# A change to a kernel

A Trainium2 kernel in raw Bass. Each change is traced through the code before it is run; then its result is given, and at the end why.

## The inputs

From the reference program:

~~~python
D_MODEL = 1024
BATCH = 1
SEQ = 256
DEPTH = 4
CHUNK = 64
N_MIXERS = 3
HEAD_DIM = 64
N_HEADS = D_MODEL // HEAD_DIM
D_FF = -(-8 * D_MODEL // (3 * 256)) * 256
RMS_EPS = 1e-6
ROPE_THETA = 10000.0
RW_DECAY_LORA = max(32, int(round(1.8 * D_MODEL ** 0.5 / 32)) * 32)
RW_AAA_LORA = max(32, int(round(1.8 * D_MODEL ** 0.5 / 32)) * 32)
RW_MV_LORA = max(32, int(round(1.3 * D_MODEL ** 0.5 / 32)) * 32)
RW_GATE_LORA = max(32, int(round(0.6 * D_MODEL ** 0.8 / 32)) * 32)
RW_GN_EPS = HEAD_DIM * 1e-5
SB_QBLOCK = 128
DS_TOPK_MAX = 256
DS_IDX_HEADS = 8
DS_IDX_DIM = 64
DS_QBLOCK = CHUNK
DS_IN_WIDTH = 3 * D_MODEL + DS_IDX_HEADS * DS_IDX_DIM + DS_IDX_DIM + DS_IDX_HEADS
N_RWKV = (DEPTH + 2) // 3
N_SB = (DEPTH + 1) // 3
N_DSA = DEPTH // 3
DEPTH_2 = 2
GRID_W = 64
CTX_LEN = 256
EPS = 1e-6
N_MOD = 9
D_FF_2 = 2816
CONV_A_W = 256
CONV_A_K = 3
SGU_W = 256
SGU_GROUPS = 4
SGU_GROUP_W = SGU_W // SGU_GROUPS
CHUNK_2 = 128
DA_HEADS = 4
DA_HEAD_DIM = 64
CONF_W = 256
def setup_inputs(seed=0):
    out = dict(first_inputs(seed))
    for name, value in second_inputs(seed + 1).items():
        if name != "x":
            out[name + "_2"] = value
    return out
def setup_inputs(seed=0):
    import zlib
    import numpy as np
    out = dict(_drawn_inputs(seed))
    spreads = {}
    factors = {'norm_mix': 3.098,
     'norm_ffn': 3.861,
     'rw_w1': 8.0,
     'rw_w2': 8.0,
     'rw_a0': 3.478,
     'rw_v0': 8.0,
     'rw_v1': 3.573,
     'rw_v2': 3.525,
     'rw_k_k': 5.325,
     'rw_k_a': 3.224,
     'rw_ln_w': 7.197,
     'rw_ln_b': 7.513,
     'ds_q_norm': 8.0,
     'ds_k_norm': 8.0,
     'norm_g_2': 4.588,
     'sgu_b_2': 56.1,
     'lam_p_2': 3.077,
     'subln_g_2': 200.0,
     'conf_db_2': 64.0,
     'conf_ln_g_2': 200.0,
     'conf_ln_b_2': 200.0,
     'final_g_2': 23.686}
    for name, (base, spread) in spreads.items():
        noise = np.random.default_rng([zlib.crc32(name.encode()), seed]).standard_normal(out[name].shape)
        drawn = base * np.exp(spread * noise) if base else spread * noise
        out[name] = jnp.asarray(drawn.astype(out[name].dtype))
    for name, factor in factors.items():
        out[name] = (out[name] * factor).astype(out[name].dtype)
    return out
~~~

## The kernel

This version passes the check below. Parts that the changes do not touch are left out, as marked.

~~~python
from contextlib import ExitStack, contextmanager
import numpy as np
import concourse.bass as bass
import concourse.mybir as mybir
F32 = mybir.dt.float32
F32R = mybir.dt.float32r
ACT = mybir.ActivationFunctionType
ALU = mybir.AluOpType
AX_X = mybir.AxisListType.X
P = 128
S = 256
TT = S // P
D = 1024
C = D // P
H = 16
DH = 64
# ... lines 17 to 19 left out
CHUNK = 64
NCH = S // CHUNK
# ... lines 22 to 30 left out
RING = 4
# ... lines 32 to 57 left out
    def after(self, eng, sem, n=1):
        have = self.at(eng, sem) + n
        self.start(eng, sem, have)
        if (sem, name_of(eng)) in self.turns:
            i, per = self.turns[sem, name_of(eng)]
            assert have > 0
            return i * per + have
        return have if have > 0 else None
# ... lines 66 to 72 left out
        for sem, k in per.items():
# ... lines 74 to 84 left out
        self.tiles = TT if tokens_out else 1 + max(p[4] for p in panels)
# ... lines 86 to 93 left out
    return Projection(name, C, [(w, 0, 0, 1, 0, operand)], by_chunk=True)
# ... lines 95 to 133 left out
    for lv in range(6):
# ... lines 135 to 139 left out
    at, cols, n = {}, [], 0
    for name, a in parts.items():
        a = np.asarray(a, np.float32)
        at[name] = (n, a.shape[1])
# ... lines 144 to 147 left out
    rows, at, n = [], {}, 0
# ... lines 149 to 151 left out
        at[name] = n
# ... lines 153 to 156 left out
    rows, at, n = [], {}, 0
    for name, k in (("conv_a_w_2", CA_K * D2), ("conf_dw_2", CF_K * D2), ("conf_db_2", D2),
                    ("conf_ln_g_2", D2), ("conf_ln_b_2", D2)):
        at[name] = n
# ... lines 161 to 163 left out
def build(nc, a, out, CONST_AT):
# ... lines 165 to 168 left out
    ADA_GROUPS = N_MOD * D // ADA_N
    ADA_FIRST = ADA_GROUPS - 4 * NCH
    ADA_SETS = 3
    with ExitStack() as ctx:
        place = [-(-nc.sbuf_base // 64) * 64]
        def sb(name, cols, dt=F32, at=None):
            off = place[0] if at is None else at
            t = nc.alloc_sbuf_tensor_at(name, [P, cols], dt, offset=off)
            if at is None:
                place[0] += -(-cols * 4 // 64) * 64
            return t
        def sem(name):
            return ctx.enter_context(nc.semaphore(name))
        def v3(t, n=S):
            return t[:, :].rearrange("p (c t) -> p c t", t=n)
# ... lines 184 to 190 left out
        CTX = sb("CTX", C * S)
# ... lines 192 to 207 left out
        W = []
# ... lines 209 to 215 left out
        SQSUM, SQLAST = (sb(f"sq{k}", S, at=w_at[5] + (C // 2 + k) * S * 4) for k in range(2))
# ... lines 217 to 224 left out
        bank = [ctx.enter_context(nc.psum_tensor(f"bank{i}", [P, 512], F32)) for i in range(8)]
        def const(name):
            o, n = CONST_AT[name]
            return cst[:, o:o + n]
        VEC_v, VEC2_v = v3(VEC, AW)[:, :, AW - NV:AW], v3(VEC2, NV2)
# ... lines 230 to 234 left out
        after, repeat = counts.after, counts.repeat
# ... lines 236 to 277 left out
        dve_step = sem("dve_step")
        act_step = sem("act_step")
        out_landed = sem("out_landed")
        head_in = sem("head_in")
# ... lines 282 to 296 left out
        gram_ready = sem("gram_ready")
        turned_ready = sem("turned_ready")
        turned_taken = sem("turned_taken")
        gram_taken = sem("gram_taken")
        inv_half = sem("inv_half")
        inv_half_taken = sem("inv_half_taken")
        inv_off = sem("inv_off")
        inv_taken = sem("inv_taken")
        rhs_ready = sem("rhs_ready")
        rhs_taken = sem("rhs_taken")
        sol_ready = sem("sol_ready")
# ... lines 308 to 313 stand in the diff
        exps_ready = sem("exps_ready")
        later_in = sem("later_in")
        later_ready = sem("later_ready")
        logit_ready = sem("logit_ready")
        att_ready = sem("att_ready")
        heads_out = sem("heads_out")
# ... lines 320 to 363 left out
        AH_v, AL_v = v3(AH, AW), v3(AL)
        A = (AH_v[:, :, 0:S], AL_v)
        A_SHIFTED = (AH_v[:, :, 0:S + 2], AL_v)
        OUT = (v3(OUTH), v3(OUTL))
        HID = (v3(HH), v3(HL))
        BR = (v3(BRH), v3(BRL))
# ... lines 370 to 381 left out
        for layer in range(DEPTH):
            if layer % 3 == 0:
                for j, n in enumerate("rkv"):
# ... lines 385 to 388 left out
            elif layer % 3 == 1:
                for j, n in enumerate("qkv"):
                    plan(dense(f"sb.{n}", a["sb_w_qkv"][0], j * D, D, A, tokens_out=n == "v"))
                plan(dense("sb.out", a["sb_w_out"][0], 0, D, OUT))
            else:
                plan(dense("ds.qi", a["ds_w_in"][0], 3 * D, IDX_H * DH, A))
# ... lines 395 to 442 left out
        def steps_of(eng, g, per, step, peel=False, last_straight=False):
            full = g.steps // g.body
            first = 1 if peel or any(counts.at(eng, x) < 0 for x in per) else 0
            last = full - (1 if last_straight else 0)
            for s in range(first * g.body):
                step(s, s % g.body)
            if last - first > 1:
                with repeat(eng, last - first, per) as i:
                    for j in range(g.body):
                        step((i + first) * g.body + j, j)
                begin = last * g.body
# ... lines 454 to 472 left out
        def sp_direct(sp, name):
# ... lines 474 to 476 left out
            before = sum(x.n_panels for x in order[:order.index(g)] if not x.direct)
            for rnd in range(ADA_GROUPS):
                if rnd == 1:
                    sp.wait_ge(panels_done, before)
                for j in range(RING):
# ... lines 482 to 486 left out
                    dst, landed = ada_slot(rnd, j)
# ... lines 488 to 490 left out
        def sp_panels(sp, name):
# ... lines 492 to 494 left out
            def step(s, j):
                for k in range(g.pps):
                    slot = (g.p0 + j * g.pps + k) % RING
                    if behind_direct and isinstance(s, int) and s * g.pps + k < RING:
                        last = int(order[at - 1].name[3:]) * ADA_GROUPS * RING + RING * (ADA_GROUPS - ADA_SETS)
                        sp.wait_ge(direct_used, last + s * g.pps + k + 1)
# ... lines 501 to 516 left out
        def act_round(act, g, q):
            slot, n = (g.p0 + q) % RING, g.panels[q % g.pps][3] * g.width
            act.wait_ge(raw_landed[slot], after(act, raw_landed[slot], 16))
            act.activation(whi[slot][:, 0:n], raw[slot][:, 0:n], ACT.Copy).then_inc(hi_ready, 1)
# ... lines 521 to 615 left out
        SCALED, SQUARE = bank[5][:, 0:S], bank[5][:, S:2 * S]
        def chunks_until(own, s):
            return s if own or s == 0 else s + 1
        def act_high_parts(act, name, until):
            f = FFN[name]
            for c in range(high_made[0], until):
# ... lines 622 to 626 left out
                if f.gain is None:
                    dst, made = (SQLAST[:, :], last_square) if c == C - 1 else (SQUARE, hi_part)
                    act.activation(dst, xc, ACT.Square).then_inc(made, 1)
# ... lines 630 to 633 left out
                act.activation(AH_v[:, c, 0:S], xc, ACT.Copy, scale=f.gain(c)).then_inc(hi_part, 1)
# ... lines 635 to 746 left out
        def dve_tiles(dve, name, take, per=None, by_hand=False):
# ... lines 748 to 755 left out
        def take_copy(dve, dst, scale=None):
# ... lines 757 to 763 left out
        def take_tokens(dve, dst):
            def take(s, j, banks):
                for tt in range(TT):
                    dve.tensor_copy(dst[:, tt, bass.ds(s * S, S)], banks[tt][:, 0:S]).then_inc(bank_free, 1)
# ... lines 768 to 777 left out
        def split(dve, src, dst=None):
# ... lines 779 to 785 left out
        def act_norm(act, x, h=None, shift=None):
# ... lines 787 to 792 left out
            for c in range(C):
# ... lines 794 to 797 left out
                else:
                    act.activation(o, i, ACT.Copy).then_inc(hi_part, 1)
# ... lines 800 to 804 left out
        def dve_norm(dve, x, gain, h, shift=None, to_operand=True):
# ... lines 806 to 808 left out
            def rest(c):
                o = slice(c * S, (c + 1) * S)
# ... lines 811 to 817 left out
            for c in range(C):
                o = slice(c * S, (c + 1) * S)
# ... lines 820 to 846 left out
        def act_ffn(act, name):
# ... lines 848 to 862 left out
            def gate(s, j, k):
# ... lines 864 to 866 left out
                if k == 1:
                    act.wait_ge(gate_ready, after(act, gate_ready))
                    g_in = bank[6][:, (j % 2) * S:(j % 2 + 1) * S]
                    if f.shift is None:
# ... lines 871 to 876 left out
        def pe_norm_sums(pe):
            for k, (t, made) in enumerate(((SQSUM, partial_squares), (SQLAST, last_square))):
# ... lines 879 to 899 left out
        def dve_ffn(dve, name):
# ... lines 901 to 912 left out
            def step(s, j):
# ... lines 914 to 916 left out
                if f.shift is not None:
# ... lines 918 to 920 left out
                if f.shift is not None:
# ... lines 922 to 925 left out
                if f.shift is None:
# ... lines 927 to 939 left out
        def pe_heads(pe, mat, src, chunks=C, first=4, ready=head_in):
# ... lines 941 to 946 left out
        def dve_heads(dve, take, chunks=C, first=4):
            for c in range(0, chunks, 2):
                dve.wait_ge(head_sums, after(dve, head_sums))
                n = min(2, chunks - c) * S
                op = take(slice(c * S, c * S + n), bank[first + c // 2][:, 0:n])
# ... lines 952 to 957 left out
        log_probe = sb("log_probe", 1)
        LAM = sb("LAM", 8)
        RW_H, RW_D, RW_XA, RW_XB, RW_R, RW_K, RW_A, RW_CUM, RW_G = W[0], W[1], W[2], CTX, W[3], W[4], W[6], W[7], W[8]
        RW_T, KEPT = W[8], LAM
        RW_Q, RW_P, RW_B, RW_C, RW_Y, RW_BONUS = W[3], W[0], W[1], W[4], W[6], W[2]
# ... lines 963 to 969 stand in the diff
        KK_MIN = 1e-24
        HALF = [slice(h * Q4 // 2, (h + 1) * Q4 // 2) for h in range(2)]
        INV_BANKS = [(bank[0], bank[1], bank[2]), (bank[3], bank[4], bank[6])]
        OUT_BANKS, STATE_BANKS = (bank[5], bank[4]), (bank[2], bank[6])
        ADA_BANK = bank[7]
# ... lines 975 to 981 left out
        both = [sb(f"both{l}", N_MOD * C * 2) for l in range(D2)]
# ... lines 983 to 1022 left out
        def pe_lora_out(pe, part, act_known=False):
# ... lines 1024 to 1027 left out
            for t in range(C):
                if t >= len(banks):
                    pe.wait_ge(lora_taken, after(pe, lora_taken))
                o, cols = banks[t % len(banks)][:, 0:S], slice(t * P, (t + 1) * P)
# ... lines 1032 to 1044 left out
        def act_lora_mid(act, part):
# ... lines 1046 to 1049 left out
            elif name == "a":
                op = act.activation(lora_wa[64:128, :], bank[4][64:128, 0:S], ACT.Copy)
            elif name == "v":
                op = act.activation(lora_gv[32:64, :], bank[4][32:64, 0:S], ACT.Copy)
# ... lines 1054 to 1057 left out
        def act_lora_out(act, part, j):
            name = part[0]
            dst = {"w": RW_CUM, "a": RW_A, "v": RW_XA, "g": RW_G}[name]
            banks = lora_banks(name)
            for t in range(C):
                act.wait_ge(lora_out, after(act, lora_out))
                o, i = dst[:, t * S:(t + 1) * S], banks[t % len(banks)][:, 0:S]
                if name == "g":
                    op = act.activation(o, i, ACT.Copy)
# ... lines 1067 to 1076 left out
        def act_entry(act, layer):
# ... lines 1078 to 1083 left out
            def high(c):
                act.wait_ge(mixed_ready, after(act, mixed_ready))
                act.activation(AH_v[:, c, 0:S], rw_mixed(c), ACT.Copy).then_inc(hi_part, 1)
            for c in range(C):
# ... lines 1088 to 1090 left out
                act.activation(RW_H[:, c * S:(c + 1) * S], rw_h(c), ACT.Copy).then_inc(h_copied, 1)
# ... lines 1092 to 1098 left out
        def pe_entry(pe, layer):
# ... lines 1100 to 1106 left out
            for k in range(C):
# ... lines 1108 to 1110 left out
                for t in range(C):
                    ps = bank[t // 2][:, (t % 2) * S:(t % 2 + 1) * S]
                    wh, wl = (w[slot][:, t * P:(t + 1) * P] for w in (whi, wlo))
                    for n, (w, o) in enumerate(((wh, oh), (wh, ol), (wl, oh))):
# ... lines 1115 to 1156 left out
        def act_rwkv(act, layer):
# ... lines 1158 to 1169 left out
            for c in range(C):
                cs, scale = slice(c * S, (c + 1) * S), vec("rw_k_k", j, c)
                act.activation(RW_P[:, cs], RW_K[:, cs], ACT.Copy, scale=scale)
                op = act.activation(RW_B[:, cs], RW_K[:, cs], ACT.Square, scale=scale)
# ... lines 1174 to 1179 left out
            for c in range(C):
                cs = slice(c * S, (c + 1) * S)
# ... lines 1182 to 1189 left out
            act.wait_ge(exp_ready, after(act, exp_ready))
            act.activation(RW_CUM[:, :], RW_CUM[:, :], ACT.Exp, scale=-DECAY).then_inc(exp_ready, 1)
            act.wait_ge(exp_ready, after(act, exp_ready))
            for s in range(4, C):
                tile(s)
            act_ada_rows(act, bank[0], ADA_FIRST)
# ... lines 1196 to 1206 stand in the diff
                        act.activation(IT[:, h], banks[0][:, h], ACT.Copy).then_inc(inv_half_taken, 1)
                    if ch == 1 and lv < 5:
                        if lv == 1:
                            act.wait_ge(bonus_gated, after(act, bonus_gated))
                        for c in (2 * lv - 2, 2 * lv - 1):
                            cs = slice(c * S, (c + 1) * S)
                            op = act.activation(RW_G[:, cs], RW_G[:, cs], ACT.Copy, scale=vec("rw_ln_w", layer // 3, c))
                        if lv == 4:
                            op.then_inc(gate_scaled, 1)
                act_ada_rows(act, ADA_BANK, 4)
# ... lines 1217 to 1222 stand in the diff
            def squared_pair(p):
                act.wait_ge(centred, after(act, centred))
                act.activation(RW_B[:, pairs[p]], CENTRED[p][:, :], ACT.Square).then_inc(centre_squares, 1)
            for slot in range(RING):
                counts.start(act, raw_landed[slot], 16 * out_panels.p0 // RING)
            act_round(act, out_panels, 0)
# ... lines 1229 to 1235 left out
            for p in range(4):
                act.wait_ge(spread_ready, after(act, spread_ready))
                act.activation(SPREAD[p][:, :], SPREAD[p][:, :], ACT.Ln, bias=eps[:, 2:3], scale=1.0 / DH).then_inc(act_step, 1)
# ... lines 1239 to 1241 left out
            for p in range(4):
                act.wait_ge(y_gated, after(act, y_gated))
                act.activation(OUTH[:, pairs[p]], SPREAD[p][:, :], ACT.Copy).then_inc(hi_part, 1)
# ... lines 1245 to 1258 left out
        def pe_ada_turn(pe, ps, groups):
            n = 32 * groups
            pe.wait_ge(ada_rows, after(pe, ada_rows))
            for k in range(ADA_N // P):
                mm = pe.transpose(ps[:, k * P:k * P + n], ada_tok[0:n, k * P:(k + 1) * P], const("ident")[0:n, 0:n])
            mm.then_inc(ada_turned, 1)
        def act_ada_rows(act, ps, groups):
            act.wait_ge(direct_used, after(act, direct_used, RING * groups))
            act.activation(ada_tok[0:32 * groups, :], ps[0:32 * groups, :], ACT.Copy).then_inc(ada_rows, 1)
        def act_ada_place(act, l, ps, first, groups):
# ... lines 1269 to 1271 left out
            for g in range(groups):
                op = act.activation(o[:, g], ps[:, :].rearrange("p (k m) -> p k m", k=k)[:, :, 32 * g:32 * g + 2], ACT.Copy)
# ... lines 1274 to 1279 left out
                for half in range(2):
                    pe_ada_half(pe, rnd, half, bank[0])
            return ada_round
        def pe_scan(pe, layer):
            V = rw_values(layer)
            halves = [[(c, slice(DH * hh, DH * hh + DH)) for c in range(C // 2 * h, C // 2 * (h + 1)) for hh in range(2)]
# ... lines 1286 to 1291 stand in the diff
                if v in ADA_VISITS:
                    if ch and v == 0:
                        pe.wait_ge(ada_ready, after(pe, ada_ready))
                    n = ADA_VISITS.index(v)
                    pe_ada_half(pe, ADA_FIRST + RING * ch + n // 2, n % 2, ADA_BANK)
                elif v == VISITS - 4:
                    pe_ada_turn(pe, ADA_BANK, 4)
            pe.wait_ge(scan_in, after(pe, scan_in))
            pe.wait_ge(ada_ready, after(pe, ada_ready))
            for ch in range(NCH):
                def tok(t, c, r):
# ... lines 1303 to 1365 stand in the diff
        def pe_rwkv(pe, layer):
            parts = lora_parts(layer)
            pe_entry(pe, layer)
            if layer == 0:
                pe_small_tables(pe)
            pe.wait_ge(lora_landed, after(pe, lora_landed, 16 * (9 if layer else 7)))
# ... lines 1372 to 1385 left out
            pe_heads(pe, const("headones"), RW_B, ready=keys_ready)
            for s in range(2, 6):
                tile(s)
            pe_heads(pe, const("headones"), RW_B)
# ... lines 1390 to 1400 left out
            for p in range(4):
                if p % 2 == 0:
                    pe.wait_ge(head_in, after(pe, head_in))
                for c in range(2):
                    cs = slice((2 * p + c) * S, (2 * p + c + 1) * S)
                    mm = pe.matmul(CENTRED[p][:, c * S:(c + 1) * S], CENTRE[:, :], RW_Y[:, cs], start=True, stop=True)
                mm.then_inc(centred, 1)
            for p in range(4):
                pe.wait_ge(centre_squares, after(pe, centre_squares))
                for c in range(2):
                    cs = slice((2 * p + c) * S, (2 * p + c + 1) * S)
                    mm = pe.matmul(SPREAD[p][:, c * S:(c + 1) * S], const("headones"), RW_B[:, cs], start=True, stop=True)
# ... lines 1413 to 1418 left out
        def dve_scan(dve, layer):
            def masked(dst, src, mask):
                return dve.tensor_tensor(dst.rearrange("p (c t) -> p c t", t=DH), src.rearrange("p (c t) -> p c t", t=DH),
                                         const(mask).unsqueeze(1).to_broadcast([P, dst.shape[1] // DH, DH]), ALU.mult)
            def eye_minus(t):
                v = t.rearrange("p (c t) -> p c t", t=DH)
                return dve.scalar_tensor_tensor(v, v, -1.0, const("eye64").unsqueeze(1).to_broadcast([P, C, DH]),
# ... lines 1426 to 1444 stand in the diff
                        last = dve.tensor_tensor(IY[:, h], IY[:, h], banks[1][:, h], ALU.subtract)
                        if lv < 5:
                            dve.tensor_tensor(IX[:, h], IX[:, h], banks[2][:, h], ALU.subtract)
                            last = masked(LOFF[:, h], L_[:, h], f"lower{lv + 1}")
                        last.then_inc(inv_taken, 1)
                        dve.wait_ge(inv_taken, after(dve, inv_taken))
                    if ch == 0 and lv < 5:
                        if lv == 1:
                            dve.wait_ge(lora_taken, after(dve, lora_taken, 8))
                        for c in (2 * lv - 2, 2 * lv - 1):
                            cs = slice(c * S, (c + 1) * S)
                            op = dve.scalar_tensor_tensor(RW_BONUS[:, cs], RW_BONUS[:, cs], vec("rw_ln_b", layer // 3, c),
                                                          RW_G[:, cs], ALU.add, ALU.mult)
                        if lv == 4:
                            op.then_inc(bonus_gated, 1)
                            dve.wait_ge(bonus_gated, after(dve, bonus_gated))
                    elif ch == 0:
                        dve.scalar_tensor_tensor(CENTRE[:, :], const("headones"), -1.0 / DH, const("ident"),
                                                 ALU.mult, ALU.add).then_inc(centre_made, 1)
# ... lines 1464 to 1473 stand in the diff
                        dve.tensor_tensor(STATE[:, h], STATE[:, h], src, ALU.add).then_inc(dve_step, 1)
                        dve.wait_ge(dve_step, after(dve, dve_step))
                        src = STATE[:, h]
                    dve.tensor_tensor(STATE[:, h].rearrange("p (c t) -> p c t", t=DH), src.rearrange("p (c t) -> p c t", t=DH),
                                      wend[:, cs, ch:ch + 1].to_broadcast([P, C // 2, DH]), ALU.mult).then_inc(state_ready, 1)
                    dve.wait_ge(state_ready, after(dve, state_ready))
            dve.wait_ge(head_in, after(dve, head_in, 2))
        def dve_rwkv(dve, layer):
            j = layer // 3
            V = rw_values(layer)
            dve_entry(dve, layer)
            def mixed(k, dst):
                for c in range(C):
                    cs = slice(c * S, (c + 1) * S)
                    op = dve.scalar_tensor_tensor(dst[:, cs], RW_D[:, cs], vec("rw_mix", 6 * j + k, c), RW_H[:, cs],
# ... lines 1489 to 1515 left out
            kk, b, t = RW_P, RW_B, RW_T
            def blended_value(s, j, banks):
                o, first, ps = V[:, s * S:(s + 1) * S], VF[:, s * S:(s + 1) * S], banks[0][:, 0:S]
# ... lines 1519 to 1523 left out
            tile = dve_tiles(dve, f"rw{layer}.v", blended_value if layer else take_copy(dve, V), by_hand=True)
# ... lines 1525 to 1528 left out
            for c in range(C):
                cs = slice(c * S, (c + 1) * S)
                op = dve.tensor_tensor_scan(RW_CUM[:, cs], const("carry"), RW_CUM[:, cs], 0.0, ALU.mult, ALU.add)
# ... lines 1532 to 1539 left out
            for c in range(C):
                cs = slice(c * S, (c + 1) * S)
                op = dve.scalar_tensor_tensor(b[:, cs], RW_R[:, cs], vec("rw_r_k", j, c), RW_K[:, cs], ALU.mult, ALU.mult)
            op.then_inc(head_in, 1)
            dve.wait_ge(head_in, after(dve, head_in))
# ... lines 1545 to 1557 left out
            dve_heads(dve, lambda s, ps: dve.tensor_tensor(RW_BONUS[:, s], ps, V[:, s], ALU.mult)).then_inc(bonus_ready, 1)
# ... lines 1559 to 1561 left out
            g64 = [x[:, :].rearrange("p (g t) -> p g t", t=CHUNK) for x in (kk, RW_CUM)]
            dve.tensor_tensor(g64[0][:, :, 1:CHUNK], g64[0][:, :, 1:CHUNK], g64[1][:, :, 0:CHUNK - 1], ALU.mult)
            dve.tensor_copy(WEND[:, :].unsqueeze(2), g64[1][:, :, CHUNK - 1:CHUNK])
            dve.tensor_tensor(RW_Q[:, :], RW_R[:, :], RW_CUM[:, :], ALU.mult)
            dve.tensor_tensor(RW_C[:, :], RW_K[:, :], RW_XB[:, :], ALU.mult)
# ... lines 1567 to 1569 left out
            yc = RW_P
            pairs = [slice(2 * p * S, 2 * (p + 1) * S) for p in range(4)]
# ... lines 1572 to 1601 left out
        def head_rows(hd):
            return slice(DH * (hd % 2), DH * (hd % 2) + DH), hd // 2
        def pe_sb(pe):
# ... lines 1605 to 1615 left out
            def later(hd):
                pe.wait_ge(later_in, after(pe, later_in))
                m, o = SB_MASKED[hd % 4], bank[6 + hd % 2]
                for st in range(TT):
                    for qt in range(st, TT):
                        for kt in range(st, qt + 1):
                            at = [SB_AT[x] + (qt - x) * P for x in (st, kt)]
                            mm = pe.matmul(o[:, at[0]:at[0] + P], const("after") if kt == st else ones[:, :],
                                           m[:, at[1]:at[1] + P], start=kt == st, stop=kt == qt)
                mm.then_inc(later_ready, 1)
            def output(hd):
# ... lines 1627 to 1630 left out
                for qt in range(TT):
                    for st in range(qt + 1):
                        at = SB_AT[st] + (qt - st) * P
                        mm = pe.matmul(bank[c % 2][r, qt * P:(qt + 1) * P], VT_[:, st * D + hd * DH:st * D + (hd + 1) * DH],
# ... lines 1635 to 1694 left out
        def dve_sb(dve, layer):
# ... lines 1696 to 1698 left out
            def masked(hd):
                b = hd % 4
                dve.wait_ge(exps_ready, after(dve, exps_ready))
                ps = bank[SB_BANK[b]][:, 0:SB_N]
                dve.scalar_tensor_tensor(SB_SP[b], ps, 0.0, SB_SP[b], ALU.max, ALU.add).then_inc(dve_step, 1)
                dve.wait_ge(dve_step, after(dve, dve_step))
                dve.tensor_tensor(SB_MASKED[b], SB_SP[b], const("earlier"), ALU.mult).then_inc(later_in, 1)
                dve.tensor_tensor(SB_LOG[hd % 8], ps, SB_SP[b], ALU.subtract).then_inc(dve_step, 1)
                dve.wait_ge(dve_step, after(dve, dve_step))
                dve.wait_ge(later_in, after(dve, later_in))
# ... lines 1709 to 1712 left out
            def weights(hd):
                dve.wait_ge(att_raw, after(dve, att_raw))
                o = SB_LOG[hd % 8]
                dve.tensor_tensor(o, o, const("earlier"), ALU.mult).then_inc(att_ready, 1)
# ... lines 1717 to 1761 left out
        def sp_ds_small(sp):
            w = a["ds_w_in"][0]
            for k in range(2):
                sp.dma_start(
                    kiw[:, :].rearrange("p (c m) -> p c m", m=P)[:, :, k * DH:(k + 1) * DH],
                    w[:, DS_COLS:DS_COLS + DH].rearrange("(c p) m -> p c m", p=P)).then_inc(small_landed, 16)
            sp.dma_start(wiw[:, :].rearrange("p (c m) -> p c m", m=IDX_H),
                                         w[:, DS_COLS + DH:DS_COLS + DH + IDX_H].rearrange("(c p) m -> p c m", p=P)).then_inc(small_landed, 16)
        def pe_ds(pe):
# ... lines 1771 to 1791 left out
            def square_sums(squares):
                pe.wait_ge(head_in, after(pe, head_in))
# ... lines 1794 to 1799 left out
            for st in range(C):
# ... lines 1801 to 1803 left out
                if st == 2:
                    pe.wait_ge(head_in, after(pe, head_in))
# ... lines 1806 to 1824 left out
            for st in range(G["ds.v"].steps):
# ... lines 1826 to 1830 left out
                if st == 2:
                    pe.wait_ge(head_in, after(pe, head_in))
# ... lines 1833 to 1835 left out
            def turn(hd):
# ... lines 1837 to 1861 left out
        def act_ds(act):
# ... lines 1863 to 1870 left out
            def inverse_norms():
                for k in range(4):
                    act.wait_ge(ds_sums, after(act, ds_sums))
                    act.activation(bank[4 + k][:, :], bank[4 + k][:, :], ACT.Ln, bias=eps[:, 0:1],
                                   scale=1.0 / DH).then_inc(act_step, 1)
# ... lines 1876 to 1909 left out
            def turned(hd):
# ... lines 1911 to 1913 left out
                act.activation(DS_PT[hd % 2], bank[6 + hd % 2][:, :], ACT.Copy).then_inc(att_turned_taken, 1)
# ... lines 1915 to 1920 left out
        def dve_ds(dve, layer):
# ... lines 1922 to 1934 left out
            def rotated(t, chunks=C):
                dve_heads(dve, lambda c, ps: dve.tensor_tensor(t[:, c], ps, t[:, c], ALU.add), chunks).then_inc(head_in, 1)
                dve.wait_ge(head_in, after(dve, head_in))
            def normed(t):
# ... lines 1939 to 1942 left out
                op.then_inc(head_in, 1)
                dve.wait_ge(head_in, after(dve, head_in))
# ... lines 1945 to 1973 left out
            def selected():
                dve.tensor_tensor(SC2, SC2, SC, ALU.is_equal).then_inc(dve_step, 1)
                dve.wait_ge(dve_step, after(dve, dve_step))
                dve.tensor_scalar(SEL, SC2, HIDE, None, ALU.mult).then_inc(head_in, 1)
                dve.wait_ge(head_in, after(dve, head_in))
# ... lines 1979 to 1985 left out
            dve.tensor_scalar(WI[:, :], bank[5][:, 0:TT * IDX_H], IDX_H ** -0.5 * DH ** -0.5, None, ALU.mult).then_inc(dve_step, 1)
            dve.wait_ge(dve_step, after(dve, dve_step))
            dve.wait_ge(bank_free, tiles_of("ds.qi"))
            dve.memset(SC, 0.0).then_inc(head_in, 1)
            dve.wait_ge(head_in, after(dve, head_in))
# ... lines 1991 to 2015 left out
            def logits(hd):
# ... lines 2017 to 2021 left out
                dve.scalar_tensor_tensor(l, bank[4 + hd % 2][:, :], DH ** -0.5, SEL, ALU.mult, ALU.add).then_inc(dve_step, 1)
# ... lines 2023 to 2088 left out
        def sp_setup(sp):
            sp.dma_start(cst[:, 0:IDENT], a["const"][:, 0:IDENT]).then_inc(const_landed, 16)
# ... lines 2091 to 2103 left out
        def sp_const_rest(sp):
            sp.dma_start(cst[:, IDENT:], a["const"][:, IDENT:]).then_inc(const_rest_landed, 16)
# ... lines 2106 to 2125 left out
        def pe_small_tables(pe):
# ... lines 2127 to 2129 left out
            pe.transpose(bank[5][:, 2 * NV2:2 * NV2 + 12], ROWS3[0:12, :], const("ident")[0:12, 0:12]).then_inc(vec_turned, 1)
            pe.wait_ge(vec_ready, after(pe, vec_ready, 2))
        def dve_turn_in(dve, dst, quarters=((0, 0), (1, 1), (2, 2), (3, 3))):
            for k, b in quarters:
                dve.wait_ge(x_turned, after(dve, x_turned))
                dve.tensor_copy(dst[:, k * 2 * S:(k + 1) * 2 * S], bank[b][:, :]).then_inc(x_ready, 1)
# ... lines 2136 to 2149 left out
                op = dve.tensor_scalar(STD[:, tt * P:(tt + 1) * P], const("ident"), X_INV[:, tt:tt + 1], None, ALU.mult)
# ... lines 2151 to 2201 left out
        def pe_lambda(pe):
            pe.wait_ge(lam_in, after(pe, lam_in))
            pe.matmul(bank[6][:, 0:2], const("headones"), LAM[:, 2:4], start=True, stop=True).then_inc(lam_sums, 1)
# ... lines 2205 to 2214 left out
        def dve_modulation(dve, l):
            dve.wait_ge(ada_ready, (1 + NCH) * (l + 1))
# ... lines 2217 to 2271 left out
        def pe_ffn_turning(pe, name, turn=None):
# ... lines 2273 to 2288 left out
        def dve_ffn_turning(dve, name, l, turn=None):
# ... lines 2290 to 2318 left out
        def sp_gated_unit(sp, l):
# ... lines 2320 to 2322 left out
            for g in range(SG_G):
                sp.dma_start(SGB[DH * (g % 2):DH * (g % 2) + DH, (g // 2) * P:(g // 2 + 1) * P],
                                           a["sgu_b_2"][l, g].partition_broadcast(DH)).then_inc(sgu_landed, 16)
        def keys_of(s):
            return [(DK, DV), (KC, VC)] if s == "x" else [(KC, VC)]
        def pe_total(pe, src, ps, chunks=2):
            pe.wait_ge(head_in, after(pe, head_in))
# ... lines 2330 to 2332 left out
        def dve_layer_norm(dve, t, ps):
            def centre():
# ... lines 2335 to 2340 left out
                dve.tensor_tensor(LN_SQ, t, t, ALU.mult).then_inc(head_in, 1)
                dve.wait_ge(head_in, after(dve, head_in))
# ... lines 2343 to 2357 left out
        def pe_diff(pe, s):
# ... lines 2359 to 2370 left out
            def turn(u):
# ... lines 2372 to 2387 left out
        def act_diff(act, s):
# ... lines 2389 to 2398 left out
            def copied(u):
# ... lines 2400 to 2402 left out
                act.activation(DAT[u % 2][:, 0:nk], bank[6][:, 0:nk], ACT.Copy).then_inc(da_copied, 1)
# ... lines 2404 to 2446 left out
        def pe_mix(pe, l, s):
# ... lines 2448 to 2459 left out
            def turn_v():
                pe.wait_ge(head_in, after(pe, head_in))
# ... lines 2462 to 2487 left out
            scores, turn, output = pe_diff(pe, s)
            score_at, _, turn_at, output_at, last = unit_steps(s)
# ... lines 2490 to 2516 left out
        def act_mix(act, l, s):
# ... lines 2518 to 2541 left out
            def copy_weights():
                act.wait_ge(sgu_turned, after(act, sgu_turned))
                act.activation(SGWT, bank[5][:, :], ACT.Copy).then_inc(sgu_copied, 1)
            def copy_v():
                act.wait_ge(sgu_turned, after(act, sgu_turned))
                act.activation(V_TOK, bank[6][:, :], ACT.Copy).then_inc(sgu_copied, 1)
# ... lines 2548 to 2561 left out
            score_at, _, turn_at, output_at, last = unit_steps(s)
# ... lines 2563 to 2593 left out
        def take_angles(dve, dst, sine):
            def take(st, j, banks):
                ps, cs = banks[0][:, 0:S], slice(st * S, (st + 1) * S)
                dve.tensor_tensor(sine[:, cs], ps, const("sin_axial"), ALU.mult)
                dve.tensor_tensor(dst[:, cs], ps, const("cos_axial"), ALU.mult).then_inc(bank_free, 1)
            return take
        def dve_mix(dve, l, s):
# ... lines 2601 to 2661 left out
            def signalled():
                dve.memset(da_top[:, 0:1], 0.0).then_inc(head_in, 1)
                dve.wait_ge(head_in, after(dve, head_in))
# ... lines 2665 to 2686 left out
            def normed():
                divide().then_inc(head_in, 1)
                dve.wait_ge(head_in, after(dve, head_in))
# ... lines 2690 to 2766 left out
            score_at, mix_at, _, output_at, last = unit_steps(s)
# ... lines 2768 to 2944 left out
    table, at = constants()
    arrays, views = {}, {}
    for name, value in [*inputs.items(), ("const", table)]:
        array = np.ascontiguousarray(value)
# ... lines 2949 to 2953 left out
~~~

## The check

Each version is built for the chip and then run in the instruction-level simulator with its race detector on. The run must end, and the outputs must be finite and agree with the reference within bounds. A version can fail by a data race, a semaphore race, a deadlock, NaN or inf, wrong values, a read of memory that it has not written, or a refusal by the build. The simulator fills memory that was never written with NaN and refuses most reads of bytes that still belong to an earlier tile. The race detector takes semaphore waits and drains, with what follows from them, as order. Queue order serves between TensorE's matmuls and transposes, except in the row-tile case below; on another engine it does not order a compute instruction's write after an earlier compute instruction's read, whatever the distance. It also counts as data races, when nothing orders them, two engines on one PSUM bank and 32-partition quadrant, reads included; two matmuls from different row tiles of one tiling mode into one bank and quadrant; and two Pool instructions in which different Q7 cores both read or both write the same 16 partitions, the cores being counted from each operand's start partition. A wait on an engine's compute instruction covers its earlier compute instructions. Most reads of SBUF or PSUM bytes last written under another tensor's name are refused, padding included.

## Change 1, to the kernel above

~~~diff
--- before.py
+++ after.py
@@ -308,6 +308,7 @@
         sol_taken = sem("sol_taken")
         chunk_out = sem("chunk_out")
         state_ready = sem("state_ready")
+        y_taken = sem("y_taken")
         z_ready = sem("z_ready")
         ds_z_ready = sem("ds_z_ready")
         att_raw = sem("att_raw")
@@ -963,7 +964,7 @@
         lora_wa, lora_g, lora_gv = silu[0], silu[1], hid
         WEND = sb("WEND", C * NCH)
         Q4 = 512
-        N_, GBQ, GCP, GCQ = (CTX[:, k * Q4:(k + 1) * Q4] for k in range(4))
+        GBQ, GCP, GCQ = (CTX[:, k * Q4:(k + 1) * Q4] for k in range(3))
         L_, VT, BT, CT = (W[7][:, k * Q4:(k + 1) * Q4] for k in range(4))
         work = [sb(f"scan{k}", Q4, at=l_at + k * Q4 * 4) for k in range(7)]
         IY, IX, IT, LOFF, RHS, SOL, STATE = (t[:, :] for t in work)
@@ -1196,11 +1197,12 @@
             act_lora_out(act, parts[-1], j)
             act_ada_place(act, layer // 3, bank[0], 0, ADA_FIRST)
             for ch in range(NCH):
-                for k, t in enumerate((VT, BT, CT)):
-                    act.wait_ge(turned_ready, after(act, turned_ready))
-                    act.activation(t, bank[5 + k % 2][:, :], ACT.Copy).then_inc(turned_taken, 1)
+                for t, b in ((VT, 1), (BT, 1), (CT, 0)):
+                    if ch < NCH - 1 or t is VT:
+                        act.wait_ge(turned_ready, after(act, turned_ready))
+                        act.activation(t, bank[b][:, :], ACT.Copy).then_inc(turned_taken, 1)
                 act.wait_ge(rhs_ready, after(act, rhs_ready))
-                act.activation(RHS, bank[3][:, :], ACT.Copy).then_inc(rhs_taken, 1)
+                act.activation(RHS, bank[5][:, :], ACT.Copy).then_inc(rhs_taken, 1)
                 for lv in range(1, 6):
                     for h, banks in zip(HALF, INV_BANKS):
                         act.wait_ge(inv_half, after(act, inv_half))
@@ -1217,6 +1219,11 @@
                 for h, banks in zip(HALF, INV_BANKS):
                     act.wait_ge(sol_ready, after(act, sol_ready))
                     act.activation(SOL[:, h], banks[0][:, h], ACT.Copy, scale=-1.0).then_inc(sol_taken, 1)
+                for k, h in enumerate(HALF):
+                    act.wait_ge(chunk_out, after(act, chunk_out))
+                    act.activation(v3(RW_Y)[:, k * C // 2:(k + 1) * C // 2, ch * CHUNK:(ch + 1) * CHUNK],
+                                   OUT_BANKS[k][:, h].rearrange("p (c t) -> p c t", t=CHUNK),
+                                   ACT.Copy).then_inc(y_taken if ch < NCH - 1 else head_in, 1)
                 act_ada_place(act, layer // 3, ADA_BANK, ADA_FIRST + 4 * ch, 4)
             out_panels = G[f"rw{layer}.out"]
             pairs = [slice(2 * p * S, 2 * (p + 1) * S) for p in range(4)]
@@ -1286,6 +1293,9 @@
                       for h in range(2)]
             heads = halves[0] + halves[1]
             visits = [0]
+            SIDES = (slice(0, DH), slice(DH, 2 * DH))
+            def other(r):
+                return SIDES[1 - r.start // DH]
             def fill():
                 ch, v = visits[0] // VISITS, visits[0] % VISITS
                 visits[0] += 1
@@ -1303,63 +1313,102 @@
                     return t[r, c * S + ch * CHUNK:c * S + (ch + 1) * CHUNK]
                 def sq(t, c, r):
                     return t[r, c * DH:(c + 1) * DH]
-                for k, (l, r_) in enumerate(((RW_B, RW_P), (RW_P, RW_B), (RW_C, RW_P), (RW_B, RW_Q), (RW_C, RW_Q))):
-                    if ch and k == 2:
-                        pe.wait_ge(state_ready, after(pe, state_ready, 2))
+                last = ch == NCH - 1
+                def straight(o, stat, mov, c):
+                    for r in SIDES:
+                        mm = pe.matmul(sq(o, c, r), stat(c, r), mov(c, r), start=True, stop=True)
+                    return mm
+                def crossed(o, stat, mov, c):
+                    for r, x in zip(SIDES, SIDES[::-1]):
+                        mm = pe.matmul(sq(o, c, x), stat(c, r), mov(c, r), start=True, stop=True)
+                    return mm
+                def of(t):
+                    return lambda c, r: tok(t, c, r)
+                def eye(c, r):
+                    return const("ident")[r, r]
+                for c in range(C):
+                    mm = straight(bank[0], of(RW_P), of(RW_B), c)
+                    turn = crossed(bank[1], of(V), eye, c)
+                mm.then_inc(gram_ready, 1)
+                turn.then_inc(turned_ready, 1)
+                if ch:
+                    pe.wait_ge(state_ready, after(pe, state_ready))
+                for c in range(C):
+                    straight(bank[3], of(RW_B), of(RW_P), c)
+                    mm = crossed(bank[2], of(RW_C), of(RW_P), c)
+                mm.then_inc(gram_ready, 1)
+                if ch:
+                    pe.wait_ge(state_ready, after(pe, state_ready))
+                    pe.wait_ge(y_taken, after(pe, y_taken, 2))
+                for c in range(C):
+                    straight(bank[6], of(RW_B), of(RW_Q), c)
+                    mm = crossed(bank[4], of(RW_C), of(RW_Q), c)
+                mm.then_inc(gram_ready, 1)
+                if ch:
                     for c, r in heads:
-                        mm = pe.matmul(sq(bank[k], c, r), tok(l, c, r), tok(r_, c, r), start=True, stop=True)
-                    mm.then_inc(gram_ready, 1)
-                for k, t in enumerate((V, RW_B, RW_C)):
-                    if k == 2:
-                        pe.wait_ge(turned_taken, after(pe, turned_taken))
-                    for c, r in heads:
-                        mm = pe.matmul(sq(bank[5 + k % 2], c, r), tok(t, c, r), const("ident")[r, r], start=True, stop=True)
+                        pe.matmul(sq(bank[5], c, r), tok(RW_P, c, r), sq(STATE, c, r), start=c == 0, stop=False)
+                pe.wait_ge(turned_taken, after(pe, turned_taken))
+                pe.wait_ge(gram_taken, after(pe, gram_taken))
+                if not last:
+                    for c in range(C):
+                        mm = straight(bank[1], of(RW_B), eye, c)
+                        turn = crossed(bank[0], of(RW_C), eye, c)
                     mm.then_inc(turned_ready, 1)
+                    turn.then_inc(turned_ready, 1)
                 fill()
-                pe.wait_ge(turned_taken, after(pe, turned_taken, 2))
-                pe.wait_ge(gram_taken, after(pe, gram_taken, 5))
+                pe.wait_ge(gram_taken, after(pe, gram_taken, 2))
                 for c, r in heads:
-                    if ch:
-                        pe.matmul(sq(bank[3], c, r), tok(RW_P, c, r), sq(STATE, c, r), start=True, stop=False)
-                    mm = pe.matmul(sq(bank[3], c, r), sq(GCP, c, r), sq(VT, c, r), start=not ch, stop=True)
+                    x = other(r)
+                    mm = pe.matmul(sq(bank[5], c, r), sq(GCP, c, x), sq(VT, c, x), start=not ch and c == 0, stop=c == C - 1)
                 mm.then_inc(rhs_ready, 1)
                 for lv in range(1, 6):
                     for h in range(2):
                         fill()
                         pe.wait_ge(inv_taken, after(pe, inv_taken))
-                        if lv == 1 and h == 1:
-                            pe.wait_ge(rhs_taken, after(pe, rhs_taken))
+                        if lv == 1 and h == 0 and not last:
+                            pe.wait_ge(turned_taken, after(pe, turned_taken, 2))
                         for c, r in halves[h]:
                             mm = pe.matmul(sq(INV_BANKS[h][0], c, r), sq(LOFF, c, r), sq(IY, c, r), start=True, stop=True)
                         mm.then_inc(inv_half, 1)
                     for h in range(2):
                         fill()
+                        if lv == 1 and h == 1:
+                            pe.wait_ge(gram_taken, after(pe, gram_taken))
                         pe.wait_ge(inv_half_taken, after(pe, inv_half_taken))
                         for c, r in halves[h]:
                             mm = pe.matmul(sq(INV_BANKS[h][1], c, r), sq(IX, c, r), sq(IT, c, r), start=True, stop=True)
                             if lv < 5:
                                 mm = pe.matmul(sq(INV_BANKS[h][2], c, r), sq(IT, c, r), sq(IX, c, r), start=True, stop=True)
                         mm.then_inc(inv_off, 1)
+                pe.wait_ge(rhs_taken, after(pe, rhs_taken))
                 for h in range(2):
                     fill()
                     pe.wait_ge(inv_taken, after(pe, inv_taken))
                     for c, r in halves[h]:
                         mm = pe.matmul(sq(INV_BANKS[h][0], c, r), sq(IY, c, r), sq(RHS, c, r), start=True, stop=True)
                     mm.then_inc(sol_ready, 1)
+                firsts, lasts = (0, C // 2), (C // 2 - 1, C - 1)
+                for h in range(2):
+                    for c in range(C // 2 * h, C // 2 * (h + 1)):
+                        if not last:
+                            for r in SIDES:
+                                x = other(r)
+                                pe.matmul(sq(STATE_BANKS[h], c, r), sq(CT, c, x), sq(VT, c, x), start=c in firsts, stop=False)
+                        if ch:
+                            for r in SIDES:
+                                pe.matmul(sq(OUT_BANKS[h], c, r), sq(STATE, c, r), tok(RW_Q, c, r), start=c in firsts, stop=False)
+                for h in range(2):
+                    for c, r in halves[h]:
+                        x = other(r)
+                        pe.matmul(sq(OUT_BANKS[h], c, r), sq(VT, c, x), sq(GCQ, c, x), start=not ch and c in firsts, stop=False)
                 for h in range(2):
                     fill()
                     pe.wait_ge(sol_taken, after(pe, sol_taken))
                     for c, r in halves[h]:
-                        o = sq(OUT_BANKS[h], c, r)
-                        if ch:
-                            pe.matmul(o, sq(STATE, c, r), tok(RW_Q, c, r), start=True, stop=False)
-                        pe.matmul(o, sq(VT, c, r), sq(GCQ, c, r), start=not ch, stop=False)
-                        mm = pe.matmul(o, sq(SOL, c, r), sq(GBQ, c, r), start=False, stop=True)
-                    if ch < NCH - 1:
+                        mm = pe.matmul(sq(OUT_BANKS[h], c, r), sq(SOL, c, r), sq(GBQ, c, r), start=False, stop=c in lasts)
+                    if not last:
                         for c, r in halves[h]:
-                            o = sq(STATE_BANKS[h], c, r)
-                            pe.matmul(o, sq(CT, c, r), sq(VT, c, r), start=True, stop=False)
-                            mm = pe.matmul(o, sq(BT, c, r), sq(SOL, c, r), start=False, stop=True)
+                            mm = pe.matmul(sq(STATE_BANKS[h], c, r), sq(BT, c, r), sq(SOL, c, r), start=False, stop=c in lasts)
                     mm.then_inc(chunk_out, 1)
             assert visits[0] == NCH * VISITS
             pe.wait_ge(ada_ready, after(pe, ada_ready))
@@ -1426,19 +1475,23 @@
                                                 ALU.mult, ALU.add)
             wend = WEND[:, :].rearrange("p (c n) -> p c n", n=NCH)
             for ch in range(NCH):
-                for k, (dst, mask) in enumerate(((N_, "before"), (L_, "below"), (GCP, "before"), (GBQ, "upto"), (GCQ, "upto"))):
-                    dve.wait_ge(gram_ready, after(dve, gram_ready))
-                    masked(dst, bank[k][:, :], mask).then_inc(gram_taken, 1)
-                    dve.wait_ge(gram_taken, after(dve, gram_taken))
-                masked(IY, N_, "upper0")
-                masked(IX, L_, "lower0").then_inc(dve_step, 1)
-                dve.wait_ge(dve_step, after(dve, dve_step))
-                eye_minus(IY).then_inc(dve_step, 1)
-                dve.wait_ge(dve_step, after(dve, dve_step))
+                dve.wait_ge(gram_ready, after(dve, gram_ready))
+                masked(L_, bank[0][:, :], "below")
+                masked(IX, bank[0][:, :], "lower0").then_inc(gram_taken, 1)
+                dve.wait_ge(gram_ready, after(dve, gram_ready))
+                masked(IY, bank[3][:, :], "upper0").then_inc(dve_step, 1)
+                dve.wait_ge(gram_taken, after(dve, gram_taken))
                 eye_minus(IX)
+                dve.wait_ge(dve_step, after(dve, dve_step))
+                eye_minus(IY)
                 for h in HALF:
                     masked(LOFF[:, h], L_[:, h], "lower1").then_inc(inv_taken, 1)
+                masked(GCP, bank[2][:, :], "before").then_inc(gram_taken, 2)
+                dve.wait_ge(gram_ready, after(dve, gram_ready))
+                masked(GBQ, bank[6][:, :], "upto")
+                masked(GCQ, bank[4][:, :], "upto").then_inc(gram_taken, 1)
                 dve.wait_ge(inv_taken, after(dve, inv_taken, 2))
+                dve.wait_ge(gram_taken, after(dve, gram_taken, 3))
                 for lv in range(1, 6):
                     for h, banks in zip(HALF, INV_BANKS):
                         dve.wait_ge(inv_off, after(dve, inv_off))
@@ -1464,10 +1517,7 @@
                 for k, h in enumerate(HALF):
                     dve.wait_ge(chunk_out, after(dve, chunk_out))
                     cs = slice(k * C // 2, (k + 1) * C // 2)
-                    y = dve.tensor_copy(v3(RW_Y)[:, cs, ch * CHUNK:(ch + 1) * CHUNK],
-                                        OUT_BANKS[k][:, h].rearrange("p (c t) -> p c t", t=CHUNK))
                     if ch == NCH - 1:
-                        y.then_inc(head_in, 1)
                         continue
                     src = STATE_BANKS[k][:, h]
                     if ch:
~~~

### Trace

1. The diff, hunk by hunk.
 - Semaphore `y_taken` is added.
 - `N_` goes. `GBQ, GCP, GCQ` become the first three 512-column slices of `CTX`.
 - ACT: VT, BT and CT now come from banks 1, 1 and 0, and the last chunk copies only VT. RHS comes from bank 5.
 - ACT takes over the copy of `OUT_BANKS` (5, 4) into `RW_Y`, incrementing `y_taken` or `head_in`.
 - PE: helpers `SIDES` and `other` are added.
 - PE: grams go to banks 0, 3, 2, 6, 4 and turns to banks 1, 1, 0. Some are crossed to the other 64 partitions. RHS, output and state sums are regrouped with new `start`/`stop` flags.
 - DVE: masks are reordered, `gram_taken` gets increments 1, 2, 1, and the y copy leaves DVE.

2. Gram counts. Do the waits balance? PE increments `gram_ready` three times per chunk, after banks 0, 3+2 and 6+4, and DVE waits three times. DVE adds 1+2+1 = 4 to `gram_taken`. PE waits 1, then 2, then 1, so thresholds are 1, 3, 4 in chunk 0 and 5, 7, 8 in chunk 1. DVE waits for itself at 1, then 3 more. The totals agree, and no wait needs a later instruction of its own engine.

3. Turn counts. In chunks 0 to 2 PE increments `turned_ready` three times and ACT takes three. PE waits 1, then 2 at `lv == 1 and h == 0`. In chunk 3 it is one and one, because ACT skips BT and CT and PE has `if not last`. Neither BT nor CT is read there, since their readers are also under `if not last`. This closes.

4. DVE hazards. `masked(IX, ...)` increments `gram_taken`, and its wait precedes `eye_minus(IX)` and covers the earlier L_ write. `IY` increments `dve_step`, waited for before `eye_minus(IY)`. The LOFF masks then signal `inv_taken`, whose first value covers the earlier IX and IY writes for PE. GCP's increment of 2 precedes PE's threshold 3; GBQ and GCQ complete before threshold 4. PE reads GCQ only after that. Ordered.

5. Bank reuse in the chunk. Bank 1 gets V, then BT after the first `turned_taken`. Bank 0 gets L, then CT after the first `gram_taken`. Bank 0 as `INV_BANKS[0][0]` waits for both later turns. Bank 3 is covered by `inv_taken`, and bank 2 by threshold 3. Banks 4 and 6 are first overwritten in the second half of level 1, behind threshold 4. Bank 5 as output is written after `rhs_taken`. All of these close across engines.

6. Reuse across chunks. Bank 2 holds half 0 of the state, read by DVE before the first `state_ready`. Bank 6 holds half 1, before the second. Banks 5 and 4 are read by ACT before `y_taken` reaches 2, and PE waits for that before `RW_Q` grams and the bank 5 STATE product. Two `y_taken` increments in each of chunks 0 to 2 match the PE waits in chunks 1 to 3. The last chunk's two `head_in` increments match `dve.wait_ge(head_in, after(dve, head_in, 2))`.

7. Placement of crossed values. For head r=0:64, crossed V puts VT on 64:128. GCP, GCQ and CT also lie there, so `sq(GCP,c,x)` meets `sq(VT,c,x)`. BT, GBQ and SOL are straight and stay on r. The pairing is mathematically consistent. The old N gram and the new bank 3 gram are both RW_B by RW_P, and L remains RW_P by RW_B.

8. Flags. Bank 5 in chunk 1 has `start=c == 0` for both r. Each clears its own pair of quadrants over the whole bank; later columns find clear bits and overwrite, and the GCP product then adds. `firsts = (0, 4)` gives one start per output bank and side. Per the Trainium skill's PSUM page, `first_mm` clears bank × written quadrants, so no partial sum loses its bits.

9. Row tiles are the next question, since crossed operands change the contraction partitions while the output stays. Take chunk 1, c=0, head r=0:64, out bank 5. `pe.matmul(sq(OUT_BANKS[h], c, r), sq(STATE, c, r), tok(RW_Q, c, r), ...)` contracts partitions 0:64, so row tile 0, output partitions 0:64. Then `pe.matmul(sq(OUT_BANKS[h], c, r), sq(VT, c, x), sq(GCQ, c, x), ...)` contracts 64:128, so row tile 64, output the same partitions 0:64 of bank 5. Both are 64×64 tiles of one mode. Before the change both used r.

10. Does anything order that pair? Between them stand only more state and output matmuls of the first `for h` loop. The next loop begins with no `wait_ge` and no `fill()`. The preceding wait is `inv_taken`, and `rhs_taken` is earlier still; both refer to work issued before the STATE products. The Trainium skill's PSUM page says different row tiles may not access one bank at the same time and software must synchronise them; two such writes into one bank × quadrant raise the collision error. The check's queue-order allowance excludes exactly this case. The pair is unordered for chunks 1, 2 and 3.

11. Could in-order completion rescue it? The TensorE page says matmuls start and end in program order, but also that different tiles overlap with starts about 4 ns apart. The tiles thus stream together, and in-order completion is not the missing separation.

12. Similar places. In bank 5 for RHS, STATE (row r) and GCP (row x) have only `gram_taken` threshold 7 between them. DVE reaches that after the second `gram_ready`, issued before the STATE product, so it gives no order. In chunk 0, VT/GCQ (row x) and SOL/GBQ (row r) are separated by `sol_taken`, whose `sol_ready` increments precede the VT product. `CT` (x) and `BT` (r) in banks 2 and 6 stand alike. A `fill()` lies between these and its omitted full-array work might separate some, but the pair of step 9 has none.

13. The straight/crossed grams themselves use separate banks per row-to-column routing, so each bank quadrant has one row tile there. That part closes.

14. Semaphore, value and liveness checks close on the printed lines. The fault left is the unsynchronised pair of row tiles into the same bank and quadrants, certain by structure in chunk 1 and possibly met already in chunk 0. The forecast is a PSUM data race reported by the detector.

Verdict before the run: it fails with a data race (chance of passing: 10 in 100).

### Result

The version failed with a data race.

~~~text
PsumBankConflict: PSUM bank conflict (core 0): PE WRITE(bank5) and the earlier PE WRITE(bank5) both use PSUM bank 5, partitions 0-31, and nothing orders them: the earlier instruction is PE instruction #1148 and engine PE is only synchronized with PE instructions through #1117. PSUM collision: two Tensor Engine matmuls from different row tiles (stationary operands at SBUF partitions 64 and 0, tiling mode 64x64) write the same PSUM bank quadrant (partitions 0-63 and 0-63) without ordering. The PE array runs different row tiles of one tiling mode concurrently; on trn2 this is NRT error 1004 (PSUM_COLLISION) at 4 or more fp32 columns per matmul and silently wrong sums at 1-2 columns.
Prior Instruction I-11917 :  PE Matmult out=[dt.float32@bank5_set+192:[[512, 64], [1, 64]]] in=[dt.float32@CTX_70_set+132288:[[2048, 64], [1, 64]], dt.float32@W7_91_set+131776:[[2048, 64], [1, 64]]] start_tensor_calc=False stop_tensor_calc=False tile_size=(64, 64) tile_position=(64, 0) 
Current Instruction I-11928 :  PE Matmult wait:S[sol_taken]>=1 out=[dt.float32@bank5_set:[[512, 64], [1, 64]]] in=[dt.float32@CTX_70_set:[[2048, 64], [1, 64]], dt.float32@scan5_118_set:[[512, 64], [1, 64]]] start_tensor_calc=False stop_tensor_calc=False tile_size=(64, 64) tile_position=(0, 0) 
~~~

## Trying a fix

Step 12 found it: the chunk 0 pair VT/GCQ (I-11917, row tile 64) and SOL/GBQ (I-11928, row tile 0) in bank 5. `sol_taken` orders PE only through #1117, before prior #1148. The STATE pairs of steps 9 and 12, and CT/BT, need the same completion wait.

~~~diff
--- before.py
+++ after.py
@@ -310,4 +310,5 @@
         state_ready = sem("state_ready")
         y_taken = sem("y_taken")
+        rows_done = sem("rows_done")
         z_ready = sem("z_ready")
         ds_z_ready = sem("ds_z_ready")
@@ -1347,5 +1348,6 @@
                 if ch:
                     for c, r in heads:
-                        pe.matmul(sq(bank[5], c, r), tok(RW_P, c, r), sq(STATE, c, r), start=c == 0, stop=False)
+                        mm = pe.matmul(sq(bank[5], c, r), tok(RW_P, c, r), sq(STATE, c, r), start=c == 0, stop=False)
+                    mm.then_inc(rows_done, 1)
                 pe.wait_ge(turned_taken, after(pe, turned_taken))
                 pe.wait_ge(gram_taken, after(pe, gram_taken))
@@ -1358,4 +1360,6 @@
                 fill()
                 pe.wait_ge(gram_taken, after(pe, gram_taken, 2))
+                if ch:
+                    pe.wait_ge(rows_done, after(pe, rows_done))
                 for c, r in heads:
                     x = other(r)
@@ -1397,9 +1401,14 @@
                         if ch:
                             for r in SIDES:
-                                pe.matmul(sq(OUT_BANKS[h], c, r), sq(STATE, c, r), tok(RW_Q, c, r), start=c in firsts, stop=False)
+                                mm = pe.matmul(sq(OUT_BANKS[h], c, r), sq(STATE, c, r), tok(RW_Q, c, r), start=c in firsts, stop=False)
+                if ch:
+                    mm.then_inc(rows_done, 1)
+                    pe.wait_ge(rows_done, after(pe, rows_done))
                 for h in range(2):
                     for c, r in halves[h]:
                         x = other(r)
-                        pe.matmul(sq(OUT_BANKS[h], c, r), sq(VT, c, x), sq(GCQ, c, x), start=not ch and c in firsts, stop=False)
+                        mm = pe.matmul(sq(OUT_BANKS[h], c, r), sq(VT, c, x), sq(GCQ, c, x), start=not ch and c in firsts, stop=False)
+                mm.then_inc(rows_done, 1)
+                pe.wait_ge(rows_done, after(pe, rows_done))
                 for h in range(2):
                     fill()
~~~

Each switch of row tile inside one sum now waits for the completion of the last matmul before it: once in chunk 0 and three times in each later chunk, one increment per wait. The wait after VT/GCQ also covers CT/VT, which was issued earlier. The increments precede their waits on PE, so no deadlock arises. The risks are one more semaphore and a fault in a later chunk that the first report hid; the other bank reuses already have waits. Chance of passing: 85 in 100.

The patched version passed the check.

The run confirms that the `rows_done` waits remove the reported conflict and that no further fault shows in the simulator; the patched version was not run on a chip. No run tested the waits of the later chunks alone. The sentence "Step 12 found it" above is too generous: step 12 names the pair but calls it separated by `sol_taken`. The patch cures the fault and orders slightly more than the rule asks: half 0's SOL products now wait for half 1's VT/GCQ products, which write another bank. No other printed place needs mending.

## Why change 1 failed

The deciding rule stands in the message and on the Trainium skill's PSUM page: software must order writes from different row tiles of one tiling mode into one bank and 32-partition quadrant. Before the change every term of a sum contracted on `r`, so one quadrant met one row tile and queue order served. The change moved VT, GCP, GCQ and CT to the other side but left STATE, SOL, BT and GBQ on `r`. At 64 columns a real overlap means error 1004 on the chip; whether this pair overlaps in time was not run.

The trace in hindsight. The forecast before the first run, a PSUM data race, was right. Step 9's observation, that crossing changes the row tile but not the output partitions, decided it; the pair put first was not the one met.

Step 12 is false where it says VT/GCQ and SOL/GBQ "are separated by `sol_taken`". Its own next clause, that the `sol_ready` increments precede the VT product, shows why this orders nothing, and this is the reported pair. The same error carries over to `CT` and `BT`, which step 12 says "stand alike": the `CT` products too are issued after the `sol_ready` matmuls.

Step 14's "possibly met already in chunk 0" proved right, against step 12.

Step 12 is also inexact where it puts "only" `gram_taken` threshold 7 between the bank 5 STATE and GCP products: a `turned_taken` wait and the `gram_taken` wait at 5 stand there too. Both count work on matmuls issued before the STATE products, so they do not order the pair either.

Step 12's remark on `fill()` rested on left-out lines; the result settles that it does not order the reported pair.

The pairs of steps 9, 10 and 12 in the later chunks, and CT with BT, are likely faults too. No run reported them; the patched version orders each with `rows_done`.

To carry over. When a change moves a matmul's operands to other partitions but keeps its output, compare the row tile of every matmul that writes that bank and quadrant, whether or not they add into one sum. Between differing row tiles of one tiling mode, check that a drain stands there, or that a wait reaches, directly or through another engine, a semaphore increment attached to the earlier matmul itself or to a later TensorE matmul or transpose, not to a trailing nop.
